# A change to a kernel

A Trainium2 kernel in raw Bass. Each change is traced through the code before it is run; then its result is given, and at the end why.

## The inputs

From the reference program:

~~~python
D_MODEL = 2048
BATCH = 1
SEQ = 256
DEPTH = 1
PLE_DIM = 256
GDN_HEADS = 8
GDN_DK = 128
GDN_DV = 128
GDN_CONV = 4
GDN_CHUNK = 64
MOBA_HEADS = 8
MOBA_DH = 128
MOBA_BLOCK = 256
MOBA_TOPK = 3
MOBA_Q_BLOCK = 64
D_FF = -(-8 * D_MODEL // (3 * 256)) * 256
RMS_EPS = 1e-6
GDN_QK_W = GDN_HEADS * GDN_DK
GDN_V_W = GDN_HEADS * GDN_DV
MOBA_W = MOBA_HEADS * MOBA_DH
MIX_W = GDN_V_W + MOBA_W
IN_SPLITS = (GDN_QK_W, GDN_QK_W, GDN_V_W, GDN_V_W, GDN_HEADS, GDN_HEADS, MOBA_W, MOBA_W, MOBA_W)
IN_W = sum(IN_SPLITS)
CONV_W = 2 * GDN_QK_W + GDN_V_W
kernel_name = "hybrid_gdn_moba_parallel_heads"
_drawn_inputs = setup_inputs
def setup_inputs(seed: int = 0) -> dict:
    key = jax.random.key(seed)
    ks = jax.random.split(key, 20)
    f32 = jnp.float32
    nrm = lambda k, shape, s: jax.random.normal(k, shape, f32) * s
    gain = lambda k, shape: 1.0 + 0.02 * jax.random.normal(k, shape, f32)
    dt = jnp.exp(jax.random.uniform(ks[6], (DEPTH, GDN_HEADS), f32, np.log(1e-3), np.log(1e-1)))
    return {
        "x": jax.random.normal(ks[0], (BATCH, SEQ, D_MODEL), f32),
        "p": jax.random.normal(ks[1], (DEPTH, BATCH, SEQ, PLE_DIM), f32),
        "attn_norm": gain(ks[2], (DEPTH, D_MODEL)),
        "w_in": nrm(ks[3], (DEPTH, D_MODEL, IN_W), D_MODEL ** -0.5),
        "conv_w": nrm(ks[4], (DEPTH, CONV_W, GDN_CONV), GDN_CONV ** -0.5),
        "A_log": jnp.log(jax.random.uniform(ks[5], (DEPTH, GDN_HEADS), f32, 1.0, 16.0)),
        "dt_bias": dt + jnp.log(-jnp.expm1(-dt)),
        "gdn_norm": gain(ks[7], (DEPTH, GDN_DV)),
        "q_norm": gain(ks[8], (DEPTH, MOBA_DH)),
        "k_norm": gain(ks[9], (DEPTH, MOBA_DH)),
        "w_o": nrm(ks[10], (DEPTH, MIX_W, D_MODEL), MIX_W ** -0.5),
        "ffn_norm": gain(ks[11], (DEPTH, D_MODEL)),
        "w_gate": nrm(ks[12], (DEPTH, D_MODEL, D_FF), D_MODEL ** -0.5),
        "w_up": nrm(ks[13], (DEPTH, D_MODEL, D_FF), D_MODEL ** -0.5),
        "w_down": nrm(ks[14], (DEPTH, D_FF, D_MODEL), D_FF ** -0.5),
        "ple_norm": gain(ks[15], (DEPTH, D_MODEL)),
        "w_ple_gate": nrm(ks[16], (DEPTH, D_MODEL, D_MODEL), D_MODEL ** -0.5),
        "w_ple_proj": nrm(ks[17], (DEPTH, PLE_DIM, D_MODEL), PLE_DIM ** -0.5),
    }
def setup_inputs(seed=0):
    import zlib
    import numpy as np
    out = dict(_drawn_inputs(seed))
    spreads = {}
    factors = {'attn_norm': 4.014,
     'gdn_norm': 7.059,
     'q_norm': 8.0,
     'k_norm': 8.0,
     'ffn_norm': 12.793,
     'ple_norm': 200.0,
     'p': 8.0,
     'w_ple_gate': 8.0,
     'w_ple_proj': 8.0}
    for name, (base, spread) in spreads.items():
        noise = np.random.default_rng([zlib.crc32(name.encode()), seed]).standard_normal(out[name].shape)
        drawn = base * np.exp(spread * noise) if base else spread * noise
        out[name] = __import__('jax').numpy.asarray(drawn.astype(out[name].dtype))
    for name, factor in factors.items():
        out[name] = (out[name] * factor).astype(out[name].dtype)
    return out
~~~

## The kernel

This version passes the check below. Parts that the changes do not touch are left out, as marked.

~~~python
from contextlib import ExitStack
import concourse.bass as bass
from concourse import mybir
ALU = mybir.AluOpType
ACT = mybir.ActivationFunctionType
AX_X = mybir.AxisListType.X
F32 = mybir.dt.float32
F32R = mybir.dt.float32r
P = 128
TOK = 256
NT = TOK // P
D = 2048
KT = D // P
CB = 512
# ... lines 15 to 20 left out
BANKS = 4
RING = 4
KU = 2
LEAD = 3
# ... lines 25 to 32 left out
U_WO, B_WO = U_MIX + 6 * UPB, 14
FF_A, FF_B = 6, 5
U_GUA, B_GUA = U_WO + 4 * UPB, 18
U_DA, B_DA = U_GUA + FF_A * 2 * UPB, B_GUA + 2 * FF_A
U_GUB, B_GUB = U_DA + 4 * (FF_A * 4 // KU), B_DA + 4
U_DB, B_DB = U_GUB + FF_B * 2 * UPB, B_GUB + 2 * FF_B
U_PP, B_PP = U_DB + 4 * (FF_B * 4 // KU), B_DB + 4
# ... lines 40 to 57 left out
def plan():
    first = [("gains", 0), ("x", 0), ("x", 1)]
    gates = {U_QKV + UPB: ("baT", 0), U_QKV + 2 * UPB + 1: ("ba", 0), U_QKV + 2 * UPB + 5: ("gc", 0)}
    at = {u: [[], []] for u in range(UNITS)}
# ... lines 62 to 74 left out
    done = [0, 0]
# ... lines 76 to 95 left out
    for i, u in enumerate((U_WO - 11, U_WO - 8, U_WO - 5, U_WO - 2)):
        for k in range(2):
            at[u][k].append(("sc", 2 * i + k))
            at[u + 1][k].append(("sx", 2 * i + k))
            at[u + 2][k].append(("sn", 2 * i + k))
            at[u + 4][k].append(("pT", 2 * i + k))
            at[u + 6][k].append(("pv", 2 * i + k))
# ... lines 103 to 109 stand in the diff
    position = {s: n for n, s in enumerate(order)}
    last_read, uses, banks = [-1] * BANKS, [0] * BANKS, {}
    for n, (s, b) in enumerate(order):
        if s not in LATER:
            for key in [(s, b)] + ([(s + "+", b)] if s in TWO_BANKS else []):
# ... lines 115 to 122 left out
LAST_PIECES = ((0, 0, CB), (1, 0, CB // 2), (1, CB // 2, CB))
MIXED = (4, 5, 6)
PLAIN = [g for g in range(UPB) if g not in MIXED]
SEQ = ([("gate", g) for g in PLAIN[:4]] + [("gate", MIXED[0]), ("up", MIXED[0])] + [("gate", g) for g in PLAIN[4:]]
       + [("gate", MIXED[1]), ("up", MIXED[1])] + [("up", PLAIN[0])]
# ... lines 128 to 133 stand in the diff
        place = [16512]
        def sb(name, shape, dtype=F32, at=None):
            size = 4
            for n in shape[1:]:
                size *= n
            where = place[0] if at is None else at
            if at is None:
                place[0] += (size + 31) // 32 * 32
            return nc.alloc_sbuf_tensor_at(name, shape, dtype, offset=where)
        def sem(name):
            return ctx.enter_context(nc.semaphore(name))
# ... lines 145 to 149 left out
        w_hi = [sb(f"w_hi{i}", [P, KU, CB], F32R) for i in range(RING)]
        w_lo = [sb(f"w_lo{i}", [P, KU, CB], F32R) for i in range(RING)]
        mix = place[0]
        KIB = 1024
# ... lines 154 to 166 left out
        actT_hi = sb("actT_hi", [P, 4 * FF_A, TOK], F32R, at=mix)
        actT_lo = sb("actT_lo", [P, 4 * FF_A, TOK], F32R, at=mix + 24 * KIB)
        gate_s = [sb(f"gate_s{t}", [P, CB], at=mix + (48 + 2 * t) * KIB) for t in range(NT)]
        act_s = [sb(f"act_s{t}", [P, CB], at=mix + (52 + 2 * t) * KIB) for t in range(NT)]
        junk = sb("junk", [P, CB], at=mix + 56 * KIB)
# ... lines 172 to 187 left out
        d_hi = sb("d_hi", [P, 2 * len(PLAIN), P], F32R, at=res + 16 * KIB)
        d_lo = sb("d_lo", [P, 2 * len(PLAIN), P], F32R, at=res + (16 + len(PLAIN)) * KIB)
        F_hi = sb("F_hi", [P, len(MIXED), 3, P], F32R, at=res + (16 + 2 * len(PLAIN)) * KIB)
        assert 16 * KIB >= 2 * KIB * len(PLAIN) + 3 * len(MIXED) * P * 4
        lane = place[0]
# ... lines 193 to 198 stand in the diff
        d_raw = sb("d_raw", [P, 2, P], at=mix + 62 * KIB)
        h1_raw = sb("h1_raw", [P, 2, P], at=mix + 63 * KIB)
        xg = sb("xg", [P, 2, TOK], at=mix + 58 * KIB)
        F_raw = sb("F_raw", [P, 4, P], at=mix + 60 * KIB)
        sq = [sb(f"sq{t}", [P, CB]) for t in range(NT)]
# ... lines 204 to 225 left out
        G_ATTN, G_FFN, G_PLE, G_GDN, G_Q, G_K = 0, KT, 2 * KT, 3 * KT, 3 * KT + 1, 3 * KT + 2
        G_QS, G_OG = NROW, NROW + 1
# ... lines 228 to 244 left out
        h_ss = [sb(f"h_ss{i}", [P, NT, 4]) for i in range(2)]
        h_s, h_ms, h_rs = ([sb(f"{n}{i}", [P, NT]) for i in range(2)] for n in ("h_s", "h_ms", "h_rs"))
        pair = [[bank(f"pair{i}{t}") for t in range(2)] for i in range(2)]
        bg = [bank(f"bg{i}") for i in range(BANKS)]
        x1_bank = pair[1][0]
        raw_landed = [sem(f"raw_landed{i}") for i in range(RING)]
        hi_ready, lo_ready, unit_used = sem("hi_ready"), sem("lo_ready"), sem("unit_used")
        pair_free = [sem("pair_free0"), sem("pair_free1")]
# ... lines 253 to 268 left out
        gap_ready, exp_ready, decay_ready, kd_ready, join_mid, tt0 = (
            sem(n) for n in ("gap_ready", "exp_ready", "decay_ready", "kd_ready", "join_mid", "tt0"))
        t_ready = [sem("t_ready0"), sem("t_ready1")]
        r_ready, o_sq, o_sum, o_rstd, o_scaled, og_ready, og_hi_ready = (
            sem(n) for n in ("r_ready", "o_sq", "o_sum", "o_rstd", "o_scaled", "og_ready", "og_hi_ready"))
        z_sig, m_sq, m_sum, m_mean, m_rstd, mn_ready = (
            sem(n) for n in ("z_sig", "m_sq", "m_sum", "m_mean", "m_rstd", "mn_ready"))
        max_ready, exp_done, rsum_ready, p_ready, om_hi_ready = (
            sem(n) for n in ("max_ready", "exp_done", "rsum_ready", "p_ready", "om_hi_ready"))
        h_sq, h_sum, h_rstd, h_hi = sem("h_sq"), sem("h_sum"), sem("h_rstd"), sem("h_hi")
# ... lines 279 to 284 stand in the diff
        t3_hi_ready, t24_hi_ready, t3_lo_ready, t24_lo_ready, t_used = (
            sem(n) for n in ("t3_hi_ready", "t24_hi_ready", "t3_lo_ready", "t24_lo_ready", "t_used"))
        p1_copied, gate_sum, v_ready, up_sum = (
            sem(n) for n in ("p1_copied", "gate_sum", "v_ready", "up_sum"))
        pg_mul, out_ready, pg_full = sem("pg_mul"), sem("out_ready"), sem("pg_full")
        def where(step):
            i, use = BANK_OF[step]
            return bg[i], i, use
        def wait_full(eng, step):
            _, i, use = where(step)
            eng.wait_ge(bank_full[i], use + 1)
        def wait_read(eng, step):
            _, i, use = where(step)
            eng.wait_ge(bank_free[i], use + 1)
# ... lines 299 to 313 left out
        def wait_block(eng, last_unit):
            eng.wait_ge(unit_used, last_unit + 1)
        def wait_pair_read(eng, block):
            eng.wait_ge(pair_free[block % 2], 2 * (block // 2 + 1))
# ... lines 318 to 321 left out
        w_down = A["w_down"][0].rearrange("(k p) n -> p k n", p=P)
# ... lines 323 to 328 left out
        def _(sp):
            def load(u, j, w, k, col):
                if not isinstance(u, int) or u >= RING:
                    sp.wait_ge(lo_ready, u - (RING - 1))
                fetch(j, w, k, col)
            def fetch(j, w, k, col):
                sp.dma_start(raw[j % RING][:], w[:, k:k + KU, bass.ds(col, CB)]).then_inc(raw_landed[j % RING], 16)
# ... lines 336 to 339 left out
            for j in range(6 * UPB):
# ... lines 341 to 352 left out
                if j == 6:
                    sp.dma_start(a_log[:], A["A_log"].to_broadcast([P, HEADS])).then_inc(small_landed, 16)
                    sp.dma_start(dt_b[:], A["dt_bias"].to_broadcast([P, HEADS])).then_inc(small_landed, 16)
                if j == 8:
                    sp.dma_start(p_in[:], A["p"][0, 0].rearrange("(t p) n -> p t n", p=P)).then_inc(p_landed, 16)
            for j in range(2 * UPB):
                load(U_Z + j, j, w_in, KU * (j % UPB), C_Z + j // UPB * CB)
            with sp.Fori(0, 3) as i:
                for j in range(2 * UPB):
                    load(i * (2 * UPB) + (U_MIX + j), j, w_in, KU * (j % UPB), i * (2 * CB) + (C_MOBA + j // UPB * CB))
# ... lines 363 to 382 stand in the diff
                for j in range(2 * UPB):
                    load(i * (2 * UPB) + (U_PG + j), j, w_pg, KU * (j % UPB), i * (2 * CB) + j // UPB * CB)
            for b in range(3):
                sp.wait_ge(out_ready, NT * (b + 1))
                sp.dma_start(out_d[:, :, b * CB:(b + 1) * CB], h[:, :, b * CB:(b + 1) * CB]).then_inc(out_landed, 16)
            for n, (t, lo, up) in enumerate(LAST_PIECES):
                sp.wait_ge(out_ready, NT * 3 + n + 1)
                sp.dma_start(out_d[:, t, 3 * CB + lo:3 * CB + up], h[:, t, 3 * CB + lo:3 * CB + up]).then_inc(out_landed, 16)
            sp.wait_ge(out_landed, 16 * (3 + len(LAST_PIECES)))
        @block.gpsimd
        def _(pool):
# ... lines 394 to 436 left out
            def post(step, b):
# ... lines 438 to 478 left out
        def _(pe):
            mm, tp = nc.tensor.matmul, nc.tensor.transpose
            def use(u):
                pe.wait_ge(lo_ready, u + 1)
            def k_tile(j, kk, hi, lo, banks, first, last):
                wh, wl = w_hi[j % RING][:, kk, :], w_lo[j % RING][:, kk, :]
# ... lines 485 to 493 left out
            def burst(s):
# ... lines 495 to 526 left out
                    else:
                        pe.wait_ge(consts_ready, 1)
                        last = tp(bk[:, 0:KT], row_a[:], ident[0:KT, 0:KT])
                elif step in ("x", "hA", "hB"):
                    if step == "x":
                        pe.wait_ge(x_landed[X_PIECE_OF[b]], 16)
# ... lines 533 to 538 stand in the diff
                            o = x1_bank if (s, kk) == (("x", 0), 1) else bk
                            m = tp(o[:, kk * TOK + t * P:kk * TOK + t * P + P], h[:, t, k * P:(k + 1) * P], ident[:])
                            if (s, kk, t) == (("x", 0), 1, NT - 1):
                                m.then_inc(x1_full, 1)
                            else:
                                last = m
# ... lines 545 to 711 left out
            def straight(u0, b0, blocks, per, hi_lo, behind_3=None):
                for b in range(blocks):
                    pe.wait_ge(pair_free[(b0 + b) % 2], 2 * ((b0 + b) // 2))
                    for j in range(per):
                        u = u0 + b * per + j
                        use(u)
                        for kk in range(KU):
                            k = KU * j + kk
                            hi, lo = hi_lo(b, k)
                            last = k_tile(u, kk, hi, lo, pair[(b0 + b) % 2], k == 0, k == KU * per - 1)
                            if kk == KU - 1:
                                last.then_inc(unit_used, 1)
                            for s in AT[u][kk]:
                                burst(s)
                        if behind_3 and b == 0 and j == 3:
                            behind_3()
            straight(U_Z, B_Z, 8, UPB, lambda b, k: (xT_hi[:, k, :], xT_lo[:, k, :]))
            def mixed(b, k):
# ... lines 730 to 745 left out
            def product(o, hi, lo, wh, wl, first, last):
                mm(o, hi, wh, start=first, stop=False)
                mm(o, hi, wl, start=False, stop=False)
                return mm(o, lo, wh, start=False, stop=last)
            def mixed_units(u, j, q, n):
                first, last = q == 0, q == len(MIXED) - 1
                g, a0, a1 = MIXED[q], slice(0, P), slice(P, TOK)
                k0, k1 = KU * g, KU * g + 1
                gh, gl = w_hi[j % RING], w_lo[j % RING]
                uh, ul = w_hi[(j + 1) % RING], w_lo[(j + 1) % RING]
                use(u)
                product(bg[0][:], xT_hi[:, k0, a0], xT_lo[:, k0, a0], gh[:, 0, :], gl[:, 0, :], first, last)
                product(pair[0][0][:], xT_hi[:, k1, a0], xT_lo[:, k1, a0], gh[:, 1, :], gl[:, 1, :], False,
                        last).then_inc(unit_used, 1)
                use(u + 1)
                product(pair[1][1][:], xT_hi[:, k0, a1], xT_lo[:, k0, a1], uh[:, 0, :], ul[:, 0, :], first, False)
                product(pair[1][0][:], F_hi[:, q, 1, :], F_lo[:, q, 1, :], uh[:, 1, :], ul[:, 1, :], first,
                        False).then_inc(unit_used, 1)
                pe.wait_ge(t3_lo_ready, n)
                product(bg[2][:], F_hi[:, q, 2, :], F_lo[:, q, 2, :], t_hi[:, 2, :], t_lo[:, 2, :], first, last)
                pe.wait_ge(t24_lo_ready, n)
# ... lines 767 to 773 stand in the diff
                        if side == "up":
                            continue
# ... lines 776 to 788 stand in the diff
                        pe.wait_ge(pair_free[0], i * 2 + b0)
                    if peeled and n0 == 0 and j == 0:
                        for n in range(6):
                            wait_read(pe, ("hA", n))
                    for kk in range(KU):
                        k = KU * g + kk
                        wh, wl = w_hi[j % RING][:, kk, :], w_lo[j % RING][:, kk, :]
# ... lines 796 to 801 left out
                        if kk == KU - 1:
                            last.then_inc(unit_used, 1)
                        if peeled:
                            for s in AT[u0 + j][kk]:
                                burst(s)
                    if j == 2 and not peeled:
# ... lines 808 to 827 stand in the diff
                        wait_read(pe, ("hB", g))
                return xT_hi[:, k, :], xT_lo[:, k, :]
            straight(U_PP, B_PP, 4, 1, lambda b, k: (pT_hi[:, k, :], pT_lo[:, k, :]))
            straight(U_PG, B_PG, 3, UPB, normed)
            last_pair = pair[(B_PG + 3) % 2]
            pe.wait_ge(pair_free[(B_PG + 3) % 2], 2 * ((B_PG + 3) // 2))
# ... lines 834 to 840 left out
            for t in range(NT):
                ts = slice(t * P, t * P + P)
                for j in range(UPB - RING, UPB):
                    if t == 0:
                        use(UNITS - UPB + j)
                    for kk in range(KU):
                        k = KU * j + kk
                        wh, wl = w_hi[j % RING][:, kk, :], w_lo[j % RING][:, kk, :]
# ... lines 849 to 853 left out
        def _(act):
# ... lines 855 to 858 left out
            def split(u, j):
                act.wait_ge(raw_landed[j % RING], (u - j % RING) * (16 // RING) + 16)
                if not isinstance(u, int) or u >= RING:
                    act.wait_ge(unit_used, u - (RING - 1))
                f(w_hi[j % RING][:], raw[j % RING][:], ACT.Copy).then_inc(hi_ready, 1)
            def post(step, b, half=None):
# ... lines 865 to 883 left out
                elif step in ("x", "hA", "hB"):
                    col = {"x": G_ATTN, "hA": G_FFN, "hB": G_PLE}[step]
# ... lines 886 to 1009 left out
                elif step == "mT":
                    wait_full(act, s)
                    j = b // 2
                    col = G_QS if j < 2 else G_K
# ... lines 1014 to 1030 left out
            def x_square(q):
# ... lines 1032 to 1034 left out
                f(x_junk[:, cs], h[:, 0, cs], ACT.Square, scale=float(D) ** -0.5,
                  accum_out=x_half[0][:, q:q + 1]).then_inc(x_sq[0], 1)
# ... lines 1037 to 1085 left out
            def res_end(last_unit, i, n):
                wait_block(act, last_unit)
                bno = (B_WO if i == 0 else B_DB) + n
                wait_pair_read(act, bno)
                for t in range(NT):
                    f(junk[:], h[:, t, n * CB:(n + 1) * CB], ACT.Square, accum_out=h_ss[i][:, t, n:n + 1]).then_inc(h_sq, 1)
                    act.wait_ge(h_sq, 8 * i + 2 * n + t + 1)
# ... lines 1093 to 1103 left out
            def turned(n, kt):
                for q in range(2):
                    act.wait_ge(ff_full[q], n + 1)
                    act.wait_ge(h_rstd, 2)
                    f(actT_hi[:, bass.ds(kt + 2 * q, 2), :], bg[q][:].rearrange("p (k n) -> p k n", k=2),
                      ACT.Copy).then_inc(act_hi_ready, 1)
            def split_mixed(u, j, n, n0_first, between=None):
                act.wait_ge(t1_ready, n)
                act.wait_ge(unit_used, u - (RING - 1))
                f(w_hi[j % RING][:], raw[j % RING][:], ACT.Copy).then_inc(hi_ready, 1)
                if not n0_first:
                    act.wait_ge(t_used, n - 1)
                f(t_hi[:, 2, :], t3_raw[:], ACT.Copy).then_inc(t3_hi_ready, 1)
                if between:
# ... lines 1118 to 1130 stand in the diff
                    if peeled:
                        for k in range(2):
# ... lines 1133 to 1164 stand in the diff
                for k in range(2):
                    for s in AT[u][k]:
                        post(*s)
                if u < U_PG:
                    pp_end(u - U_PP)
# ... lines 1170 to 1186 left out
        def _(dve):
            v = nc.vector
            def split(u, j):
                dve.wait_ge(hi_ready, u + 1)
                v.tensor_tensor(w_lo[j % RING][:], raw[j % RING][:], w_hi[j % RING][:].bitcast(F32),
                                ALU.subtract).then_inc(lo_ready, 1)
# ... lines 1193 to 1195 left out
            def post(step, b, half=None):
# ... lines 1197 to 1203 left out
                if step in ("x", "hA", "hB"):
                    col = {"x": G_ATTN, "hA": G_FFN, "hB": G_PLE}[step]
                    if step == "hA" and b in MIXED:
# ... lines 1207 to 1209 left out
                        x0, x1 = xg[:, :, 0:P], xg[:, :, P:TOK]
# ... lines 1211 to 1333 left out
                    read_out(s, v.tensor_tensor(B["AT"][:], bh, B["Y"][:], ALU.mult))
# ... lines 1335 to 1466 left out
            def res_end(last_unit, i, n):
                wait_block(dve, last_unit)
                bno = (B_WO if i == 0 else B_DB) + n
                for t in range(NT):
                    o = h[:, t, n * CB:(n + 1) * CB]
                    v.tensor_tensor(o, o, pair[bno % 2][t][:], ALU.add).then_inc(pair_free[bno % 2], 1)
                if n == 3:
                    dve.wait_ge(h_sq, 8 * (i + 1))
                    v.reduce_sum(h_s[i][:], h_ss[i][:], AX_X).then_inc(h_sum, 1)
# ... lines 1476 to 1484 left out
            def turned(n, kt):
                for q in range(2):
                    dve.wait_ge(act_hi_ready, n * 2 + (q + 1))
                    ks = bass.ds(kt + 2 * q, 2)
                    v.tensor_tensor(actT_lo[:, ks, :], bg[q][:].rearrange("p (k n) -> p k n", k=2),
                                    actT_hi[:, ks, :].bitcast(F32), ALU.subtract).then_inc(ff_free[q], 1)
            def split_mixed(u, j, n, first, between):
# ... lines 1492 to 1498 left out
                v.tensor_tensor(raw[ju][:, 0, :], raw[ju][:, 0, :], raw[jg][:, 0, :], ALU.subtract).then_inc(t1_ready, 1)
                dve.wait_ge(t1_ready, n)
                v.tensor_tensor(t24_raw[:, 0, :], raw[ju][:, 1, :], raw[ju][:, 0, :], ALU.subtract).then_inc(t2_ready, 1)
                dve.wait_ge(t2_ready, n)
                v.tensor_tensor(t24_raw[:, 1, :], raw[jg][:, 1, :], t24_raw[:, 0, :], ALU.subtract).then_inc(t4_ready, 1)
                split(u, j)
                if between:
                    between()
                dve.wait_ge(t3_hi_ready, n)
                v.tensor_tensor(t_lo[:, 2, :], t3_raw[:], t_hi[:, 2, :].bitcast(F32), ALU.subtract).then_inc(t3_lo_ready, 1)
# ... lines 1509 to 1520 stand in the diff
                        split(u, j + LEAD)
                    if peeled:
                        for k in range(2):
                            for s in AT[u0 + j][k]:
# ... lines 1525 to 1531 stand in the diff
                        v.tensor_tensor(u_s[:], bg[2][:], v_s[:], ALU.add).then_inc(v_ready, 1)
                        dve.wait_ge(v_ready, i * 2 + (2 * n0 + 2))
                        v.tensor_tensor(gate_s[1][:], pair[0][1][:], u_s[:], ALU.add).then_inc(gate_sum, 1)
                    if j == 2 * UPB - 1:
                        dve.wait_ge(unit_used, i * (2 * UPB) + (u0 + 2 * UPB))
                        dve.wait_ge(pair_free[0], i * 2 + (b0 + 2))
                        v.tensor_tensor(v_s[:], pair[1][1][:], v_s[:], ALU.add).then_inc(up_sum, 1)
                        v.tensor_tensor(u_s[:], pair[1][1][:], u_s[:], ALU.add).then_inc(up_sum, 1)
                        dve.wait_ge(up_sum, i * 3 + (3 * n0 + 1))
                        v.tensor_tensor(v_s[:], pair[1][0][:], v_s[:], ALU.add).then_inc(up_sum, 1)
                        dve.wait_ge(h_rstd, 2)
                        for t, up in ((1, u_s), (0, v_s)):
# ... lines 1544 to 1575 stand in the diff
                for k in range(2):
                    for s in AT[u][k]:
                        post(*s)
                if u >= U_PG and (u - U_PG + 1) % UPB == 0:
                    b = (u - U_PG) // UPB
                    n = B_PG + b
                    pieces = LAST_PIECES if b == 3 else ((0, 0, CB), (1, 0, CB))
                    for i, (t, lo, up) in enumerate(pieces):
                        cs = slice(b * CB + lo, b * CB + up)
                        dve.wait_ge(pair_free[n % 2], 2 * (n // 2) + i + 1)
# ... lines 1586 to 1605 left out
~~~

## The check

Each version is built for the chip and then run in the instruction-level simulator with its race detector on. The run must end, and the outputs must be finite and agree with the reference within bounds. A version can fail by a data race, a semaphore race, a deadlock, NaN or inf, wrong values, a read of memory that it has not written, or a refusal by the build. The simulator fills memory that was never written with NaN and refuses most reads of bytes that still belong to an earlier tile.

## Change 1, to the kernel above

~~~diff
--- before.py
+++ after.py
@@ -103,7 +103,7 @@
     for n in range(4):
         for g in range(2):
             at[U_WO + (n + 1) * UPB + (2 if n < 3 else 1)][g].append(("hA", 2 * n + g))
-            at[(U_DB + (n + 1) * (FF_B * 4 // KU) if n < 3 else U_PP) + 3][g].append(("hB", 2 * n + g))
+            at[(U_DB + FF_B * 8 // KU + 3, U_DB + FF_B * 8 // KU + 5, U_PP - 2, U_PP + 3)[n]][g].append(("hB", 2 * n + g))
     order = first[:]
     for u in range(UNITS):
         order += ([gates[u]] if u in gates else []) + at[u][0] + at[u][1]
@@ -128,6 +128,17 @@
        + [("gate", MIXED[2]), ("up", MIXED[2])] + [("up", g) for g in PLAIN[1:]])
 assert len(SEQ) == 2 * UPB
 MIXED_END = SEQ.index(("up", MIXED[-1]))
+def down_order(n):
+    groups = n * 4 // KU
+    mixed, plain = (groups - 2, groups - 1), range(groups - 2)
+    seq = [(0, g) for g in plain]
+    for q, g in enumerate(mixed):
+        seq += [(0, g), (1, g)] + [(1, p) for p in (plain[2:] if q else plain[:2])]
+    assert len(seq) == 2 * groups
+    return seq, mixed, seq.index((1, mixed[-1]))
+MIX_GUA, MIX_DA = 0, FF_A * len(MIXED)
+MIX_GUB, MIX_DB = MIX_DA + 4, MIX_DA + 4 + FF_B * len(MIXED)
+SUMS = 8
 def build(nc, A):
     FIRST, AT, BANK_OF = plan()
     with ExitStack() as ctx:
@@ -193,6 +204,8 @@
         t_hi = sb("t_hi", [P, 3, CB], F32R, at=lane)
         t_lo = sb("t_lo", [P, 3, CB], F32R, at=lane + 6 * KIB)
         F_lo = sb("F_lo", [P, len(MIXED), 3, P], F32R, at=lane + 12 * KIB)
+        D_hi = sb("D_hi", [P, 2, 3, P], F32R, at=mix + 48 * KIB)
+        D_lo = sb("D_lo", [P, 2, 3, P], F32R, at=mix + 52 * KIB)
         v_s = sb("v_s", [P, CB], at=mix + 58 * KIB)
         u_s = sb("u_s", [P, CB], at=mix + 60 * KIB)
         t3_raw = sb("t3_raw", [P, CB], at=mix + 62 * KIB)
@@ -279,6 +292,8 @@
         act_hi_ready = sem("act_hi_ready")
         ff_full, ff_free = [sem("ff_full0"), sem("ff_full1")], [sem("ff_free0"), sem("ff_free1")]
         h1_copied = sem("h1_copied")
+        act_copied, act_form, act_rounded, down_sum = (
+            sem(n) for n in ("act_copied", "act_form", "act_rounded", "down_sum"))
         d_ready, d_rounded, xg_ready, form_ready, form_rounded = (
             sem(n) for n in ("d_ready", "d_rounded", "xg_ready", "form_ready", "form_rounded"))
         t1_ready, t2_ready, t3_ready, t4_ready = (sem(f"t{n}_ready") for n in (1, 2, 3, 4))
@@ -363,20 +378,24 @@
             for b in range(4):
                 for j in range(UPB):
                     load(U_WO + b * UPB + j, j, w_o, KU * j, b * CB)
-            for u0, u1, n, at in ((U_GUA, U_DA, FF_A, 0), (U_GUB, U_DB, FF_B, FF_A)):
+            for u0, u1, n, at, mg, md in ((U_GUA, U_DA, FF_A, 0, MIX_GUA, MIX_DA), (U_GUB, U_DB, FF_B, FF_A, MIX_GUB, MIX_DB)):
                 with sp.Fori(0, n) as i:
                     for j, (side, g) in enumerate(SEQ):
                         w = w_gate if side == "gate" else w_up
                         if j >= RING and SEQ[j - RING] in [("gate", m) for m in MIXED]:
-                            sp.wait_ge(t4_ready, i * len(MIXED) + (len(MIXED) * at + MIXED.index(SEQ[j - RING][1]) + 1))
+                            sp.wait_ge(t4_ready, i * len(MIXED) + (mg + MIXED.index(SEQ[j - RING][1]) + 1))
                             fetch(j, w, KU * g, i * CB + at * CB)
                         else:
                             load(i * (2 * UPB) + (u0 + j), j, w, KU * g, i * CB + at * CB)
-                per = n * 4 // KU
+                seq, dm, _ = down_order(n)
                 with sp.Fori(0, 2) as i:
-                    for j in range(2 * per):
-                        load(i * (2 * per) + (u1 + j), j, w_down, at * 4 + KU * (j % per),
-                             i * (2 * CB) + j // per * CB)
+                    for j, (side, g) in enumerate(seq):
+                        k, col = at * 4 + KU * g, i * (2 * CB) + side * CB
+                        if j >= RING and seq[j - RING] in [(0, m) for m in dm]:
+                            sp.wait_ge(t4_ready, i * 2 + (md + dm.index(seq[j - RING][1]) + 1))
+                            fetch(j, w_down, k, col)
+                        else:
+                            load(i * len(seq) + (u1 + j), j, w_down, k, col)
             for b in range(4):
                 load(U_PP + b, b, w_pp, 0, b * CB)
             with sp.Fori(0, 2) as i:
@@ -533,6 +552,8 @@
                     elif b % 2 == 0:
                         block = (B_WO if step == "hA" else B_DB) + b // 2
                         wait_pair_read(pe, block)
+                        if step == "hB":
+                            pe.wait_ge(down_sum, SUMS * (2 if b < 4 else 3) + 6)
                     for kk in range(2):
                         for t in range(NT):
                             k = 2 * b + kk
@@ -767,7 +788,7 @@
                 product(bg[1][:], F_hi[:, q, 0, :], F_lo[:, q, 0, :], t_hi[:, 0, :], t_lo[:, 0, :], first, last)
                 product(pair[0][1][:], xT_hi[:, k1, a1], xT_lo[:, k1, a1], t_hi[:, 1, :], t_lo[:, 1, :], False,
                         last).then_inc(t_used, 1)
-            def gate_up(i, u0, b0, n0, peeled):
+            def gate_up(i, u0, b0, n0, peeled, m0):
                 for j, (side, g) in enumerate(SEQ):
                     u = i * (2 * UPB) + (u0 + j)
                     if g in MIXED:
@@ -776,13 +797,15 @@
                         q = MIXED.index(g)
                         if q == 0:
                             pe.wait_ge(pair_free[1], i * 2 + b0)
+                            if peeled and n0:
+                                pe.wait_ge(down_sum, SUMS + 6)
                             if peeled and n0 == 0:
                                 for n in (6, 7):
                                     wait_read(pe, ("hA", n))
                             if not peeled:
                                 for n in range(2):
                                     pe.wait_ge(ff_free[n], i + n0)
-                        mixed_units(u, j, q, i * len(MIXED) + (len(MIXED) * n0 + q + 1))
+                        mixed_units(u, j, q, i * len(MIXED) + (m0 + q + 1))
                         continue
                     use(u)
                     if j == 0:
@@ -808,20 +831,76 @@
                         pe.wait_ge(pair_free[1], i * 2 + b0)
                         pe.wait_ge(gate_sum, i * 2 + 2 * n0)
                         turn_act()
-            for n, n0, ug, ud, bgt, bd in ((FF_A, 0, U_GUA, U_DA, B_GUA, B_DA), (FF_B, FF_A, U_GUB, U_DB, B_GUB, B_DB)):
-                gate_up(0, ug, bgt, n0, True)
+            def down(ud, bd, n, n0, m0, turn_last):
+                seq, dm, _ = down_order(n)
+                a0, a1 = slice(0, P), slice(P, TOK)
+                for m in range(2):
+                    c = m + (2 if n0 else 0)
+                    for j, (side, g) in enumerate(seq):
+                        u = ud + m * len(seq) + j
+                        k0, k1 = KU * g, KU * g + 1
+                        if j == 0:
+                            pe.wait_ge(pair_free[0], 2 * ((bd + 2 * m) // 2))
+                            if m == 0:
+                                for q in range(2):
+                                    pe.wait_ge(ff_free[q], n0 + n - 1)
+                        if g in dm:
+                            if side:
+                                continue
+                            q = dm.index(g)
+                            first, last = q == 0, q == 1
+                            if first:
+                                pe.wait_ge(pair_free[1], 2 * ((bd + 2 * m + 1) // 2))
+                                if m == 0:
+                                    for t in range(2):
+                                        pe.wait_ge(ff_free[t], n0 + n)
+                                if m:
+                                    pe.wait_ge(down_sum, SUMS * c - 2)
+                                if m and n0:
+                                    for s in range(4):
+                                        wait_read(pe, ("hB", s))
+                            gh, gl = w_hi[j % RING], w_lo[j % RING]
+                            uh, ul = w_hi[(j + 1) % RING], w_lo[(j + 1) % RING]
+                            count = m0 + 2 * m + q + 1
+                            use(u)
+                            product(bg[0][:], actT_hi[:, k0, a0], actT_lo[:, k0, a0], gh[:, 0, :], gl[:, 0, :], first, last)
+                            product(pair[0][0][:], actT_hi[:, k1, a0], actT_lo[:, k1, a0], gh[:, 1, :], gl[:, 1, :], False,
+                                    last).then_inc(unit_used, 1)
+                            use(u + 1)
+                            product(bg[3][:], actT_hi[:, k0, a1], actT_lo[:, k0, a1], uh[:, 0, :], ul[:, 0, :], first, last)
+                            product(pair[1][0][:], D_hi[:, q, 1, :], D_lo[:, q, 1, :], uh[:, 1, :], ul[:, 1, :], first,
+                                    False).then_inc(unit_used, 1)
+                            pe.wait_ge(t3_lo_ready, count)
+                            product(bg[2][:], D_hi[:, q, 2, :], D_lo[:, q, 2, :], t_hi[:, 2, :], t_lo[:, 2, :], first, last)
+                            pe.wait_ge(t24_lo_ready, count)
+                            product(bg[1][:], D_hi[:, q, 0, :], D_lo[:, q, 0, :], t_hi[:, 0, :], t_lo[:, 0, :], first, last)
+                            product(pair[0][1][:], actT_hi[:, k1, a1], actT_lo[:, k1, a1], t_hi[:, 1, :], t_lo[:, 1, :], False,
+                                    last).then_inc(t_used, 1)
+                            continue
+                        use(u)
+                        for kk in range(KU):
+                            k = KU * g + kk
+                            wh, wl = w_hi[j % RING][:, kk, :], w_lo[j % RING][:, kk, :]
+                            end = side == 1 and j == len(seq) - 1 and kk == KU - 1
+                            o = pair[side]
+                            product(o[0][:], actT_hi[:, k, a0], actT_lo[:, k, a0], wh, wl, not side and k == 0, end)
+                            last = product(o[1][:], actT_hi[:, k, a1], actT_lo[:, k, a1], wh, wl, k == 0, end)
+                            if kk == KU - 1:
+                                last.then_inc(unit_used, 1)
+                            for s in AT[u][kk]:
+                                burst(s)
+                        if m == 0 and j == 3:
+                            turn_last()
+            for n, n0, ug, ud, bgt, bd, mg, md in ((FF_A, 0, U_GUA, U_DA, B_GUA, B_DA, MIX_GUA, MIX_DA),
+                                                   (FF_B, FF_A, U_GUB, U_DB, B_GUB, B_DB, MIX_GUB, MIX_DB)):
+                gate_up(0, ug, bgt, n0, True, mg)
                 with pe.Fori(1, n) as i:
-                    gate_up(i, ug, bgt, n0, False)
+                    gate_up(i, ug, bgt, n0, False, mg)
                 def turn_last():
                     pe.wait_ge(pair_free[1], bd)
                     pe.wait_ge(gate_sum, 2 * (n0 + n))
                     turn_act()
-                def activations(b, k):
-                    if b == 0 and k in (0, 4 * (n - 1)):
-                        for q in range(2):
-                            pe.wait_ge(ff_free[q], n0 + (n if k else n - 1))
-                    return actT_hi[:, k, :], actT_lo[:, k, :]
-                straight(ud, bd, 4, n * 4 // KU, activations, turn_last)
+                down(ud, bd, n, n0, md, turn_last)
             def normed(b, k):
                 if b == 0 and k in (0, 12):
                     for g in (range(6) if k == 0 else (6, 7)):
@@ -1118,13 +1197,58 @@
                     between()
                 act.wait_ge(t4_ready, n)
                 f(t_hi[:, 0:2, :], t24_raw[:], ACT.Copy).then_inc(t24_hi_ready, 1)
-            def gate_up(i, u0, b0, n0, peeled):
+            def turned_forms(n0, n):
+                for q in range(2):
+                    c = q + (2 if n0 else 0)
+                    k0, k1 = 4 * (n - 1) + 2 * q, 4 * (n - 1) + 2 * q + 1
+                    act.wait_ge(ff_full[q], n0 + n)
+                    if q:
+                        act.wait_ge(ff_free[0], n0 + n)
+                    f(xg[:], bg[q][:].rearrange("p (k n) -> p k n", k=2), ACT.Copy).then_inc(act_copied, 1)
+                    act.wait_ge(act_copied, c + 1)
+                    f(actT_hi[:, k0, 0:P], xg[:, 0, 0:P], ACT.Copy)
+                    f(actT_hi[:, k1, :], xg[:, 1, :], ACT.Copy).then_inc(act_hi_ready, 1)
+                    act.wait_ge(act_form, 4 * c + 1)
+                    f(actT_hi[:, k0, P:TOK], F_raw[:, 0, :], ACT.Copy)
+                    act.wait_ge(act_form, 4 * c + 4)
+                    f(D_hi[:, q, :, :], F_raw[:, 1:4, :], ACT.Copy).then_inc(act_rounded, 1)
+            def res_squares(n):
+                wait_pair_read(act, B_DB + n)
+                for t in range(NT):
+                    f(junk[:], h[:, t, n * CB:(n + 1) * CB], ACT.Square, accum_out=h_ss[1][:, t, n:n + 1]).then_inc(h_sq, 1)
+                    act.wait_ge(h_sq, 8 + 2 * n + t + 1)
+            def down(ud, n, n0, m0):
+                seq, dm, end = down_order(n)
+                for j in range(2 * len(seq)):
+                    m, jj = divmod(j, len(seq))
+                    m2, jn = divmod(j + LEAD, len(seq))
+                    side, g = seq[jn] if m2 < 2 else (0, 0)
+                    if side and g in dm:
+                        split_mixed(ud + j + LEAD, j + LEAD, m0 + 2 * m2 + dm.index(g) + 1, False)
+                    else:
+                        split(ud + j + LEAD, j + LEAD)
+                    if j == 3:
+                        turned_forms(n0, n)
+                    for k in range(2):
+                        for s in AT[ud + j][k]:
+                            post(*s)
+                    if jj == end:
+                        c = m + (2 if n0 else 0)
+                        act.wait_ge(t_used, m0 + 2 * m + 2)
+                        for q in range(2):
+                            act.wait_ge(ff_free[q], n0 + n)
+                        if c:
+                            act.wait_ge(down_sum, SUMS * c)
+                        f(v_s[:], bg[0][:], ACT.Copy).then_inc(p1_copied, 1)
+                    if n0 and jj in (end + 2, len(seq) - 1):
+                        res_squares(2 * m + (jj > end + 2))
+            def gate_up(i, u0, b0, n0, peeled, m0):
                 for j in range(2 * UPB):
                     u = i * (2 * UPB) + (u0 + j + LEAD)
                     side, g = SEQ[j + LEAD] if j + LEAD < 2 * UPB else ("gate", 0)
                     if side == "up" and g in MIXED:
                         q = MIXED.index(g)
-                        split_mixed(u, j + LEAD, i * len(MIXED) + (len(MIXED) * n0 + q + 1), peeled and n0 == 0 and q == 0,
+                        split_mixed(u, j + LEAD, i * len(MIXED) + (m0 + q + 1), peeled and n0 == 0 and q == 0,
                                     None if peeled or q else lambda: turned(i + (n0 - 1), i * 4 - 4))
                     else:
                         split(u, j + LEAD)
@@ -1133,32 +1257,18 @@
                             for s in AT[u0 + j][k]:
                                 post(*s)
                     if j == MIXED_END:
-                        act.wait_ge(t_used, i * len(MIXED) + len(MIXED) * (n0 + 1))
+                        act.wait_ge(t_used, i * len(MIXED) + (m0 + len(MIXED)))
                         f(act_s[1][:], bg[0][:], ACT.Copy).then_inc(p1_copied, 1)
                         act.wait_ge(h_rstd, 2)
                         for t in range(NT):
                             act.wait_ge(gate_sum, i * 2 + (2 * n0 + t + 1))
                             f(gate_s[t][:], gate_s[t][:], ACT.Silu, scale=h_rs[0][:, t:t + 1]).then_inc(pair_free[0], 1)
-            for n, n0, ug, ud, bgt in ((FF_A, 0, U_GUA, U_DA, B_GUA), (FF_B, FF_A, U_GUB, U_DB, B_GUB)):
-                gate_up(0, ug, bgt, n0, True)
+            for n, n0, ug, ud, bgt, mg, md in ((FF_A, 0, U_GUA, U_DA, B_GUA, MIX_GUA, MIX_DA),
+                                               (FF_B, FF_A, U_GUB, U_DB, B_GUB, MIX_GUB, MIX_DB)):
+                gate_up(0, ug, bgt, n0, True, mg)
                 with act.Fori(1, n) as i:
-                    gate_up(i, ug, bgt, n0, False)
-                per = n * 4 // KU
-                if n0 == 0:
-                    for j in range(4 * per):
-                        split(ud + j + LEAD, j + LEAD)
-                        if j == 3:
-                            turned(n0 + n - 1, 4 * (n - 1))
-                else:
-                    for j in range(4 * per):
-                        split(ud + j + LEAD, j + LEAD)
-                        if j == 3:
-                            turned(n0 + n - 1, 4 * (n - 1))
-                        for k in range(2):
-                            for s in AT[ud + j][k]:
-                                post(*s)
-                        if (j + 1) % per == 0:
-                            res_end(ud + j, 1, j // per)
+                    gate_up(i, ug, bgt, n0, False, mg)
+                down(ud, n, n0, md)
             for u in range(U_PP, UNITS):
                 if u + LEAD < UNITS:
                     split(u + LEAD, u + LEAD)
@@ -1509,12 +1619,76 @@
                 dve.wait_ge(t24_hi_ready, n)
                 v.tensor_tensor(t_lo[:, 0:2, :], t24_raw[:], t_hi[:, 0:2, :].bitcast(F32),
                                 ALU.subtract).then_inc(t24_lo_ready, 1)
-            def gate_up(i, u0, b0, n0, peeled):
+            def turned_forms(n0, n):
+                for q in range(2):
+                    c = q + (2 if n0 else 0)
+                    k0, k1 = 4 * (n - 1) + 2 * q, 4 * (n - 1) + 2 * q + 1
+                    dve.wait_ge(act_copied, c + 1)
+                    if q:
+                        dve.wait_ge(ff_free[0], n0 + n)
+                    x0, x1 = xg[:, :, 0:P], xg[:, :, P:TOK]
+                    v.tensor_tensor(F_raw[:, 0, :], x1[:, 0, :], x1[:, 1, :], ALU.add).then_inc(act_form, 1)
+                    v.tensor_tensor(F_raw[:, 3, :], x0[:, 0, :], x1[:, 0, :], ALU.subtract).then_inc(act_form, 1)
+                    dve.wait_ge(act_form, 4 * c + 2)
+                    v.tensor_tensor(F_raw[:, 1, :], F_raw[:, 0, :], x0[:, 0, :], ALU.subtract).then_inc(act_form, 1)
+                    dve.wait_ge(act_form, 4 * c + 3)
+                    v.tensor_tensor(F_raw[:, 2, :], x0[:, 1, :], F_raw[:, 1, :], ALU.subtract).then_inc(act_form, 1)
+                    dve.wait_ge(act_hi_ready, 2 * (n0 + n - 1) + q + 1)
+                    v.tensor_tensor(actT_lo[:, k0, 0:P], xg[:, 0, 0:P], actT_hi[:, k0, 0:P].bitcast(F32), ALU.subtract)
+                    v.tensor_tensor(actT_lo[:, k1, :], xg[:, 1, :], actT_hi[:, k1, :].bitcast(F32), ALU.subtract)
+                    dve.wait_ge(act_rounded, c + 1)
+                    v.tensor_tensor(actT_lo[:, k0, P:TOK], F_raw[:, 0, :], actT_hi[:, k0, P:TOK].bitcast(F32), ALU.subtract)
+                    v.tensor_tensor(D_lo[:, q, :, :], F_raw[:, 1:4, :], D_hi[:, q, :, :].bitcast(F32),
+                                    ALU.subtract).then_inc(ff_free[q], 1)
+            def add(o, a, b, done, count=None):
+                if count:
+                    dve.wait_ge(down_sum, count)
+                v.tensor_tensor(o, a, b, ALU.add).then_inc(done, 1)
+            def down(ud, n, n0, m0):
+                seq, dm, end = down_order(n)
+                for j in range(2 * len(seq)):
+                    m, jj = divmod(j, len(seq))
+                    m2, jn = divmod(j + LEAD, len(seq))
+                    side, g = seq[jn] if m2 < 2 else (0, 0)
+                    if side and g in dm:
+                        split_mixed(ud + j + LEAD, j + LEAD, m0 + 2 * m2 + dm.index(g) + 1, False, None)
+                    else:
+                        split(ud + j + LEAD, j + LEAD)
+                    if j == 3:
+                        turned_forms(n0, n)
+                    for k in range(2):
+                        for s in AT[ud + j][k]:
+                            post(*s)
+                    c = m + (2 if n0 else 0)
+                    d0 = SUMS * c
+                    (o00, o10), (o01, o11) = [[h[:, t, b * CB:(b + 1) * CB] for t in range(NT)] for b in (2 * m, 2 * m + 1)]
+                    if jj == end:
+                        dve.wait_ge(p1_copied, (FF_A + FF_B if n0 else FF_A) + c + 1)
+                        add(o00, o00, v_s[:], down_sum)
+                        add(o00, o00, pair[0][0][:], pair_free[0], d0 + 1)
+                        add(v_s[:], bg[1][:], v_s[:], down_sum)
+                        add(u_s[:], bg[2][:], v_s[:], down_sum, d0 + 2)
+                    if jj == end + 1:
+                        add(o10, o10, u_s[:], down_sum, d0 + 3)
+                        add(o10, o10, pair[0][1][:], pair_free[0], d0 + 4)
+                        add(v_s[:], bg[3][:], v_s[:], down_sum)
+                        add(u_s[:], bg[3][:], u_s[:], down_sum)
+                    if jj == end + 2:
+                        add(o01, o01, v_s[:], down_sum, d0 + 5)
+                        add(o11, o11, u_s[:], down_sum, d0 + 6)
+                    if jj == len(seq) - 1:
+                        wait_block(dve, ud + j)
+                        add(o01, o01, pair[1][0][:], pair_free[1], d0 + 7)
+                        add(o11, o11, pair[1][1][:], pair_free[1], d0 + 8)
+                        if n0 and m:
+                            dve.wait_ge(h_sq, 16)
+                            v.reduce_sum(h_s[1][:], h_ss[1][:], AX_X).then_inc(h_sum, 1)
+            def gate_up(i, u0, b0, n0, peeled, m0):
                 for j in range(2 * UPB):
                     u = i * (2 * UPB) + (u0 + j + LEAD)
                     side, g = SEQ[j + LEAD] if j + LEAD < 2 * UPB else ("gate", 0)
                     if side == "up" and g in MIXED:
-                        split_mixed(u, j + LEAD, i * len(MIXED) + (len(MIXED) * n0 + MIXED.index(g) + 1),
+                        split_mixed(u, j + LEAD, i * len(MIXED) + (m0 + MIXED.index(g) + 1),
                                     peeled and n0 == 0 and g == MIXED[0],
                                     None if peeled or g != MIXED[0] else lambda: turned(i + (n0 - 1), i * 4 - 4))
                     else:
@@ -1525,7 +1699,7 @@
                                 post(*s)
                     if j == MIXED_END:
                         p1 = act_s[1]
-                        dve.wait_ge(p1_copied, i + (n0 + 1))
+                        dve.wait_ge(p1_copied, i + (n0 + (2 if n0 else 0) + 1))
                         v.tensor_tensor(v_s[:], bg[1][:], p1[:], ALU.add).then_inc(v_ready, 1)
                         v.tensor_tensor(gate_s[0][:], pair[0][0][:], p1[:], ALU.add).then_inc(gate_sum, 1)
                         dve.wait_ge(v_ready, i * 2 + (2 * n0 + 1))
@@ -1544,32 +1718,12 @@
                             dve.wait_ge(up_sum, i * 3 + (3 * n0 + 3 - t))
                             v.scalar_tensor_tensor(out=act_s[t][:], in0=up[:], scalar=h_rs[0][:, t:t + 1],
                                                    in1=gate_s[t][:], op0=ALU.mult, op1=ALU.mult).then_inc(pair_free[1], 1)
-            for n, n0, ug, ud, bgt in ((FF_A, 0, U_GUA, U_DA, B_GUA), (FF_B, FF_A, U_GUB, U_DB, B_GUB)):
-                gate_up(0, ug, bgt, n0, True)
+            for n, n0, ug, ud, bgt, mg, md in ((FF_A, 0, U_GUA, U_DA, B_GUA, MIX_GUA, MIX_DA),
+                                               (FF_B, FF_A, U_GUB, U_DB, B_GUB, MIX_GUB, MIX_DB)):
+                gate_up(0, ug, bgt, n0, True, mg)
                 with dve.Fori(1, n) as i:
-                    gate_up(i, ug, bgt, n0, False)
-                per = n * 4 // KU
-                if n0 == 0:
-                    for j in range(4 * per):
-                        split(ud + j + LEAD, j + LEAD)
-                        if j == 3:
-                            turned(n0 + n - 1, 4 * (n - 1))
-                        if (j + 1) % per == 0:
-                            b = j // per
-                            wait_block(dve, ud + j)
-                            for t in range(NT):
-                                o = h[:, t, b * CB:(b + 1) * CB]
-                                v.tensor_tensor(o, o, pair[b % 2][t][:], ALU.add).then_inc(pair_free[b % 2], 1)
-                else:
-                    for j in range(4 * per):
-                        split(ud + j + LEAD, j + LEAD)
-                        if j == 3:
-                            turned(n0 + n - 1, 4 * (n - 1))
-                        for k in range(2):
-                            for s in AT[ud + j][k]:
-                                post(*s)
-                        if (j + 1) % per == 0:
-                            res_end(ud + j, 1, j // per)
+                    gate_up(i, ug, bgt, n0, False, mg)
+                down(ud, n, n0, md)
             for u in range(U_PP, UNITS):
                 if u + LEAD < UNITS:
                     split(u + LEAD, u + LEAD)
~~~

### Trace

1. The hunks in order.
 - `plan`: "hB" bursts move to U_DB units 8·FF_B/KU+3, +5, U_PP-2, U_PP+3.
 - `down_order`, MIX_* bases, SUMS=8.
 - `D_hi`, `D_lo` at mix+48K and mix+52K, 3 KiB each, over gate_s and act_s.
 - Four semaphores: act_copied, act_form, act_rounded, down_sum.
 - SP: down fetches follow `seq`, t4_ready guards raw slots of mixed groups.
 - PE: hB waits down_sum; gate_up gets m0; `down` uses bg[0..3], pair[0], pair[1].
 - ACT: turned_forms, res_squares, down. DVE: `turned_forms`, `add` and `down`, with the sums into h.

2. Sequences. FF_A=6: groups=12, mixed (10,11), plain 0..9. seq: ten (0,g), then (0,10),(1,10),(1,0),(1,1),(0,11),(1,11),(1,2)..(1,9): 10+4+10=24 = 2·12. end=15. FF_B=5: groups=10, plain 0..7, (0,8),(1,8) at 8,9, (1,0),(1,1) at 10,11, mixed 12,13, then six: 20. end=13. Both lengths divide by RING=4, so j%RING in PE with j local to m equals that of the global j. Unit counts 2·24=48=4·12 and 2·20=40 agree with U_GUB and U_PP.

3. Mix counts: A gate/up 18, MIX_DA=18, MIX_GUB=22, GUB 15, MIX_DB=37. t counts: m0+2m+q+1 is 19..22, then gate B from 23. SP waits i·2+(md+index+1): the same. ACT `act.wait_ge(t_used, m0+2m+2)` after the second mixed group: 20, 22. Consistent.

4. Algebra of the mixed product. D order is F_raw[1:4]: D0=F_raw1=S2, D1=F_raw2=S4, D2=F_raw3=S3. Winograd: S1=a21+a22, S2=S1-a11, S3=a11-a21, S4=a12-S2. Here x1[0] is a21 and x1[1] a22. In PE pair[0][1] uses actT k1 a1 (a22) times t_hi[1] (t4), bg[3] uses actT k0 a1, now S1, times up[0], which split_mixed overwrote with T1. D1=S4 times up[1] (b22), D2=S3 times T3, D0=S2 times T2. T4=b21-T2 with sign: `raw[jg][1]-T2`, so C21=U3+P4 with P4=a22·(b21-T2)=a22·T4. DVE: v=P1+P6, u=v+P7(bg[2]); o10 += u + a22·; v+=P5(bg[3]) gives C12, plus S4·b22 in pair[1][0]; u+=P5 gives C22. C11=P1+pair[0][0]. Correct.

5. PSUM accumulation. Plain side 0 uses pair[0] from k==0 with start on `not side and k==0` for o[0] and `k == 0` for o[1]. For side 0, both start. For side 1, pair[1][0] is started by the mixed product `first`, and the plain one uses start False. pair[1][1] has no mixed product; (1,0) comes at j=12, after the first mixed: k==0 starts it there. The ending is the last unit. pair[0][0] and pair[0][1] stop at `last`. The (1,0) plain adds to pair[1][0] without start after the mixed start at q==0. Right.

6. bg banks and earlier uses. bg[0],bg[1] hold the transposed activations; m==0 waits ff_free ≥ n0+n before the mixed start, which DVE increments after its read chain. But turned_forms copies bg[q] to xg, and ff_free[q] comes after. bg[2],bg[3]: bg[2] was last read by DVE through v_ready in gate_up, followed by gate_sum; turn_last waits gate_sum 2(n0+n), so it is ordered. bg[3] in phase A: earlier uses by BANK_OF of hA; unit U_GUA waits wait_read of hA 0..7, covering bg[3]'s readers if earlier uses of that bank were hA. For phase B m=0, down_sum readers of bg[3] (values 5,6 of chunk 1) are covered by `down_sum ≥ SUMS+6` at gate B. hB steps in phase B: m=1, waits on hB 0..3 reads before the mixed at j=8.

7. When are hB 0..3 posted in B? U_DB+8·5/2+3=U_DB+23 = m=1 j=3, and U_DB+25 = j=5. Both g give hB 0,1 at j=3, 2,3 at j=5. PE bursts at those units; then mixed at j=8. Burst hB b=0: wait_pair_read(B_DB+0) and down_sum ≥ 22: chunk 2's d0=16, values 17..22 cover o00,o10,o01,o11 partially; the pair adds: o00 final is pair_free[0] 1, o10 final pair_free[0] 2. Block b//2=0 covers columns of block 0. For b=2, block 1 waits pair_free[1]. DVE does the m=0 finals by jj=19, before m=1 j=3. Bank use: hB banks bg[0..3] are free of m=0's sums? down_sum≥22 means bg[3] read (values 21,22 are o01,o11; the bg[3] reads are 19.. ). Listed: v_s 17 is o00, 18 v_s(bg1), 19 u_s(bg2), 20 o10, ... 

8. Recount of the increments. jj==end: o00 (+1), pair_free, v_s (+1 =2), u_s (=3). end+1: o10 (=4), v_s (=5), u_s (=6). end+2: o01 (=7), o11 (=8). Waits: d0+1 for the o00 final; d0+2 for u_s; d0+3 for o10; d0+4 for the o10 final; d0+5 for o01; d0+6 for o11; d0+7, d0+8. Each matches. Is `SUMS*c - 2` = d0_prev+6: bg[3] read done, right. bg[0] is read by ACT into v_s before p1_copied, which precedes. Overlap hazards: v_s written (+5) after u_s read it (+3). `add(v_s, bg[3], v_s)` is preceded by a wait at d0+4, so v_s (2) and u_s (3) are complete. v_s next overwritten by ACT after down_sum ≥ 8c. Good.

9. For hB ≥4: b=4,5 at U_PP-2 = U_DB+38 (m=1, j=18), b=6,7 at U_PP+3. Sums of chunk 3: d0=24, end=13, end+2=15. The wait 8·3+6=30 at j=18 is satisfied by DVE at j=14. b=4 needs block 2, columns 1024–1536, whose finals come at end and end+1. Pair_free[0] then is 2·((B_DB+2)//2+1), met. Bank reads at bg[0] by ACT are covered through p1_copied. b=6 needs block 3 finals at jj=19, u<U_PP+3. `res_squares` is on ACT at end+2 and 19, waiting pair reads of block 2m, 2m+1; DVE reaches block 2m's at jj end+1. Does ACT at jj=end+2 block something DVE needs? DVE at iteration end+1 performs split(j+LEAD), needing only hi of units ACT already split. No cycle.

10. Buffer overlap: D_hi at mix+48K spans 48–51K: gate_s[0], gate_s[1]. D_lo 52–55K: act_s[0] and half of act_s[1]. Writers: turned_forms ACT writes D_hi after act_form, after ff_full (transposes of act_s done). For q=0, D_hi[:,0] is written after ff_full[0] only; D_lo[:,0] covers 52–53.5K, i.e. act_s[0]. turn_act's bank q split is unprinted: bank q holds k tiles 2q, 2q+1 with both token halves, so bank 1's transposes still read act_s[0] columns 256–511 when ff_full[0] fires. D_lo[:,0] spans 52K–53.5K: act_s[0] bytes 0–1.5K, columns 0–383, and bank 1 reads columns 256–511. Is there an order? DVE writes D_lo[:,0] after act_hi_ready, act_rounded c+1, act_copied: all derived from ff_full[0] only. gate_s is read by DVE into act_s before pair_free[1], which turn_act waits; so D_hi is safe. D_lo against PE transposes of bank 1 is the question: does ff_full[0] follow the bank 1 transposes?

11. The body of turn_act is among the left-out lines, so its increment placement is not shown; bank 0's increment alone would leave DVE writing columns 256–383 of act_s[0] under pending PE reads. In phase A, the same holds for xg at 58K (58–60K) and v_s at 58–60K: xg is [P,2,256]·4=2 KiB, exactly v_s; F_raw 60–62K is exactly u_s. v_s, u_s of the last gate trip are read by DVE before pair_free[1], which turn_last waits. ACT's write follows ff_full. Safe. t3_raw at 62K is not touched by F_raw (2 KiB).

12. xg rewrite for q=1 waits ff_free[0], so DVE's reads are over. F_raw likewise. act_hi_ready counts 2(n0+n-1)+q+1, one per q: matches. The un-signalled `f(actT_hi[:, k0, 0:P])` is followed by a signalled instruction on ACT; completion on the strict FIFO lets act_hi_ready cover it. PE reads actT from k0=4(n-1)=20 in A, group 10: mixed, behind ff_free. But plain groups 0..9 read k 0..19. Good; group 10 = k 20,21 for q=0, group 11 = k 22,23.

13. gate_up of phase B overwrites gate_s over D_hi: DVE's p1_copied wait follows t_used of B. ACT writes act_s[1] (54–56K) after t_used ≥ 25; PE is in order past A's down. Good. p1_copied in B: n0+2+1=9 for i=0: A made 6+2=8, then 9. `down` B: 11+2+1=14: 6+2+5+1. Good. junk at 56K is untouched.

14. pair_free totals in `down`: two on [0], two on [1] per chunk m; PE waits 2·((bd+2m)//2). bd parity even: B_DA=30, B_DB=44; pair_free[0] at m=1 is 32 for block 32, consistent with one block per two. gate_up waits `i*2 + b0`: B_GUB=34, met. ACT's silu increments and others are unchanged.

15. Deadlock around turned_forms: ACT at j=3 waits ff_full from turn_last after PE j=3, whose unit was split at j=0. DVE split(j+LEAD) for unit 6 needs hi by ACT, done before turned_forms. Units up to 6 suffice for PE 0..3. SP's raw waits need t4_ready by DVE at split_mixed of the up unit: mixed gate at j=10, up 11; fetch j=14 waits. DVE reaches it first. No cycle. The split for j=11 on ACT waits unit_used u-3, i.e. PE at j=7: available.

16. Weighing. Arithmetic, counts, banks and waits agree through both phases; the new risk is D_lo[:,0] over act_s[0] while bank 1 transposes may pend, whose closing line lies in unprinted turn_act. The riskiest printed access, bg[3] across chunks, is closed by `pe.wait_ge(down_sum, SUMS * c - 2)`. A pass is the leading forecast, with a race on act_s as the chief alternative.

Verdict before the run: it passes the check (chance of passing: 60 in 100).

### Result

The version failed with a data race.

~~~text
RaceCondition: Single-core race (core 0)
WRITE(D_lo_115) without proper synchronization with prior op READ(act_s0_90) which is PE instruction #3704, but this WRITE is only synchronized with PE instructions through #3703.
Prior Instruction I-5108 :  PE Matmult out=[dt.float32@bg1_set:[[512, 128], [1, 128]]] in=[dt.float32@ident_135_set:[[128, 128], [1, 128]], dt.float32@act_s0_90_set+256:[[512, 128], [1, 128]]] start_tensor_calc=True stop_tensor_calc=True is_transpose=True tile_size=(128, 128) tile_position=(0, 0) 
Current Instruction I-10649 : DVE TensorTensor out=[dt.float32r@D_lo_115_set:[[768, 128], [1, 384]]] in=[dt.float32@F_raw_122_set+128:[[512, 128], [1, 384]], dt.float32@D_hi_114_set:[[768, 128], [1, 384]]] op=AluOpType.subtract  update:S[ff_free0]++1
~~~

## Trying a fix

Step 10 found it: PE #3704 fills `bg1` from `act_s0` at 256; DVE's `D_lo[:, 0]` write, ordered only through #3703, covers columns 0 to 383. It must wait for `ff_full[1]`; the DVE line before it delays nothing earlier. `D_hi` lies over `gate_s`, already read.

~~~diff
--- before.py
+++ after.py
@@ -1638,4 +1638,5 @@
                     v.tensor_tensor(actT_lo[:, k1, :], xg[:, 1, :], actT_hi[:, k1, :].bitcast(F32), ALU.subtract)
                     dve.wait_ge(act_rounded, c + 1)
+                    dve.wait_ge(ff_full[1], n0 + n)
                     v.tensor_tensor(actT_lo[:, k0, P:TOK], F_raw[:, 0, :], actT_hi[:, k0, P:TOK].bitcast(F32), ALU.subtract)
                     v.tensor_tensor(D_lo[:, q, :, :], F_raw[:, 1:4, :], D_hi[:, q, :, :].bitcast(F32),
~~~

`ff_full[1]` reaches 6 in the first phase and 11 in the second, the counts ACT already awaits for q=1. PE's bank 1 transposes likely need nothing from this pass's `ff_free`, so no cycle appears, and `D_lo[:, 1]` was already behind that count. The added wait is redundant for q=1. What remains is a second fault further on, in the sums, the moved `hB` bursts or left-out buffer placements; the printed counts agree. Chance of passing: 77 in 100.

The patched version passed the check.

The run confirms that ordering DVE behind `ff_full[1]` removes the race and adds no deadlock; the patched version was not run on a chip. The patch cures the fault and keeps the whole change. The body of `turn_act` is left out, so that `ff_full[1]` follows every bank 1 transpose, and that these need no `ff_free` of this pass, rests on the run and not on printed lines. Placed where it is, the wait also holds back the q=0 write of `actT_lo[:, k0, P:TOK]`, which does not need it. The wait could stand one line lower, directly before the `D_lo` write.

## Why change 1 failed

The `D_lo[:, 0]` write was ordered only behind `ff_full[0]`, while a bank 1 transpose still had to read the same bytes of `act_s[0]`. The rule is that a write over bytes another engine reads must be ordered after that read has completed, by the reader's own signal or by one that comes after its completion. The message reports that this order is missing, and the Trainium skill's big-picture page agrees: engines run independently, and unsynchronised access to one memory is a real hazard. Before the change no `D_lo` lay over `act_s`.

On a chip the damage would be wrong activations in `bg[1]`. Whether the long ACT and DVE chain lets PE finish first is not run.

The trace in hindsight. Steps 10 and 11 reached the fault, yet step 16 still forecast a pass, leaning on an order that no printed line gives. The printed code already showed that `turned_forms` waits per bank on `ff_full[q]`. Nothing printed makes `ff_full[0]` cover bank 1, and two semaphores, one per bank, point the other way. A question left open there should have outweighed the agreeing counts.

Step 7 is also false where it says `down_sum` 21 and 22 are `o01` and `o11`. By step 8's own count they are `v_s` and `u_s` from `bg[3]`, and `o01` and `o11` are 23 and 24. The wait for 22 still covers those `bg[3]` reads. Its phrases that values 17 to 22 cover `o01` and `o11` in part and that the `bg[3]` reads start at 19 fail on the same count: of the four outputs those values hold only `o00` (17) and `o10` (20), and the `bg[3]` reads are 21 and 22. Step 6 is loose where unit U_GUA waits for hA 0 to 7: the printed `range(6)` at `j == 0` covers 0 to 5, and 6 and 7 are waited for before the first mixed group, which still comes before `down` uses `bg[3]`. The patched version passed without touching any of those counts.

To carry over. When a new buffer is laid over one that another engine reads, work out which instructions read the overlapping bytes, and require that each write over those bytes is ordered, directly or through a chain of waits, after a signal that covers the last of those reads. Here the last of those reads is a bank 1 transpose and the signal is `ff_full[1]`.
